# A change to a kernel

A Trainium2 kernel in raw Bass. Each change is traced through the code before it is run; then its result is given, and at the end why.

## The inputs

From the reference program:

~~~python
D_MODEL = 1024
BATCH = 1
SEQ = 1024
DEPTH = 1
CHUNK = 64
N_MIXERS = 3
PLE_DIM = 256
EPS = 1e-6
MLA_HEADS = 16
MLA_Q_LORA = 384
MLA_KV_LORA = 256
MLA_NOPE = 64
MLA_ROPE = 32
MLA_V = 64
MLA_WIDTH = MLA_HEADS * MLA_V
MLA_IN = MLA_Q_LORA + MLA_KV_LORA + MLA_ROPE + MLA_WIDTH
ROPE_THETA = 10000.0
Q_BLOCK = 128
CONV_WIDTH = 3
CONV_DIM = D_MODEL
CONV_IN = 4 * CONV_DIM
MLSTM_HEADS = 4
MLSTM_INNER = 2 * D_MODEL
MLSTM_DV = MLSTM_INNER // MLSTM_HEADS
MLSTM_DK = MLSTM_DV // 2
MLSTM_IN = 2 * MLSTM_HEADS * MLSTM_DK + 3 * MLSTM_INNER + 2 * MLSTM_HEADS
A_DK = 128
A_DV = 128
A_HEADS = D_MODEL // (2 * A_DV)
CONV_K = 4
B_DK = 128
B_DV = 128
B_HEADS = D_MODEL // (2 * B_DV)
ROPE_BASE = 10000.0
N_GROUPS = 8
EXPERTS_PER_GROUP = 8
N_EXPERTS = N_GROUPS * EXPERTS_PER_GROUP
TOP_K = 2
D_EXPERT = 256
A_QK = A_HEADS * A_DK
A_V = A_HEADS * A_DV
A_CONV = 2 * A_QK + A_V
B_QK = B_HEADS * B_DK
B_V = B_HEADS * B_DV
D_MIX = A_V + B_V
D_IN = sum(IN_SIZES)
def setup_inputs(seed=0):
    out = dict(first_inputs(seed))
    for name, value in second_inputs(seed + 1).items():
        if name != "x":
            out[name + "_2"] = value
    return out
def setup_inputs(seed=0):
    import zlib
    import numpy as np
    out = dict(_drawn_inputs(seed))
    spreads = {}
    factors = {'norm_g': 6.865,
     'mla_q_norm': 8.0,
     'mla_kv_norm': 8.0,
     'norm_a_2': 3.854,
     'norm_b_2': 4.569,
     'ffn_norm_2': 2.705,
     'final_norm_2': 2.879}
    for name, (base, spread) in spreads.items():
        noise = np.random.default_rng([zlib.crc32(name.encode()), seed]).standard_normal(out[name].shape)
        drawn = base * np.exp(spread * noise) if base else spread * noise
        out[name] = jnp.asarray(drawn.astype(out[name].dtype))
    for name, factor in factors.items():
        out[name] = (out[name] * factor).astype(out[name].dtype)
    return out
~~~

## The kernel

This version passes the check below. Parts that the changes do not touch are left out, as marked.

~~~python
import numpy as np
from contextlib import ExitStack
import concourse.bass as bass
from concourse import mybir
F32 = mybir.dt.float32
I32 = mybir.dt.int32
F32R = mybir.dt.float32r
ALU = mybir.AluOpType
ACT = mybir.ActivationFunctionType
AX = mybir.AxisListType
P = 128
D = 1024
S = 1024
T = S // P
KD = D // P
# ... lines 16 to 21 left out
BANK = 512
AH, BH, HD = 4, 4, 128
CONV_CH, TAPS = 3 * AH * HD, 4
# ... lines 25 to 61 left out
class Jobs:
    def __init__(self, base, banks, steps):
        self.banks, self.base = list(banks), dict((b, base[b]) for b in set(banks))
        for b in set(banks):
            base[b] += self.banks.count(b) * steps
    def before(self, j, t):
        b = self.banks[j]
        return t * self.banks.count(b) + (self.base[b] + self.banks[:j].count(b))
def build(nc, A, out):
    ctx = ExitStack()
    with ctx:
# ... lines 73 to 77 left out
        def dram(name, shape, dt=F32):
            return nc.dram_tensor(name, shape, dt, kind="Internal").ap()
        s_const = sem("const_in")
        s_alone = sem("register_waits")
        def wait(eng, semaphore, value):
            if not isinstance(value, int):
                eng.wait_ge(semaphore, value)
                if eng.engine in (mybir.EngineType.Pool, mybir.EngineType.SP):
                    eng.sem_inc(s_alone, 1)
            elif value > 0:
                eng.wait_ge(semaphore, value)
        ps = ctx.enter_context(nc.psum_tensor("ps", [P, 8, BANK], F32))
        bank_full = [sem(f"bank_full{b}") for b in range(8)]
        bank_free = [sem(f"bank_free{b}") for b in range(8)]
        base = [0] * 8
        def job_start(pe, jobs, j, t):
            b = jobs.banks[j]
            wait(pe, bank_free[b], jobs.before(j, t))
            return ps[:, b, :]
        def job_end(mm, jobs, j):
            mm.then_inc(bank_full[jobs.banks[j]], 1)
        def job_read(eng, jobs, j, t):
            b = jobs.banks[j]
            wait(eng, bank_full[b], jobs.before(j, t) + 1)
            return ps[:, b, :]
        def job_done(ins, jobs, j):
            ins.then_inc(bank_free[jobs.banks[j]], 1)
        def job_copied(pe, jobs, j, t):
            wait(pe, bank_free[jobs.banks[j]], jobs.before(j, t) + 1)
# ... lines 107 to 189 left out
        def setup_sp(sp):
            sp.dma_start(consts[:, :], A["c_table"]).then_inc(s_const, 16)
            sp.dma_start(x_in[0][:, :], A["x"][0, 0:P, :]).then_inc(s_xin[0], 16)
            at = ROWS["norm_g"][0]
            sp.dma_start(gain_rows[at:at + 8, :], A["norm_g"].rearrange("a (k p) -> (a k) p", p=P)).then_inc(s_small, 16)
            at = ROWS["q_norm"][0]
            sp.dma_start(gain_rows[at:at + 3, :], A["mla_q_norm"].rearrange("a (k p) -> (a k) p", p=P)).then_inc(s_small, 16)
            at = ROWS["kv_norm"][0]
            sp.dma_start(gain_rows[at:at + 2, :], A["mla_kv_norm"].rearrange("a (k p) -> (a k) p", p=P)).then_inc(s_small, 16)
            at = ROWS["attn_norm"][0]
            sp.dma_start(gain_rows[at:at + 8, :], A["attn_norm_2"].rearrange("a (k p) -> (a k) p", p=P)).then_inc(s_small, 16)
            at = ROWS["conv"][0]
            sp.dma_start(gain_rows[at:at + 48, :], A["conv_a_2"].rearrange("a k (c p) -> (a k c) p", p=P)).then_inc(s_small, 16)
            sp.dma_start(pos_i[:, :], A["positions"].rearrange("a (t p) -> p (a t)", p=P), allow_slow_non_contiguous=True).then_inc(s_small, 16)
# ... lines 204 to 206 left out
            sp.dma_start(w_q[:, :, :], A["mla_w_q_b"][0].rearrange("(k p) n -> p k n", p=P)).then_inc(s_wqkv, 16)
            sp.dma_start(w_kv[:, :, :], A["mla_w_kv_b"][0].rearrange("(k p) n -> p k n", p=P)).then_inc(s_wqkv, 16)
# ... lines 209 to 242 left out
        def two_stage(eng, step, tiles=T):
            step((0, 0, 0), None)
            with eng.Fori(0, (tiles - 2) // 2) as i:
                step((2 * i + 1, i, 1), (2 * i, i, 0))
                step((2 * i + 2, i + 1, 0), (2 * i + 1, i, 1))
            m = tiles // 2 - 1
            step((2 * m + 1, m, 1), (2 * m, m, 0))
            step(None, (2 * m + 1, m, 1))
        def three_stage(eng, step, tiles=T):
# ... lines 252 to 260 left out
        def a_sp(sp):
            def step(new, old):
                if new:
                    t, m, p = new
                    if not isinstance(t, int) or t > 0:
                        wait(sp, s_xsq, t - 1)
                        wait(sp, bank_full[1], (t - 1) * 2)
                        sp.dma_start(x_in[p][:, :], A["x"].rearrange("a (t p) n -> p (a t) n", p=P)[:, bass.ds(t, 1), :]
                                     .rearrange("p a n -> p (a n)")).then_inc(s_xin[p], 16)
# ... lines 270 to 366 left out
            def step(new, old):
                if new:
                    t, m, p = new
                    if isinstance(t, int) and t == 0:
                        v.wait_ge(s_cols, 2)
                    for j in range(2):
                        b = job_read(v, a_jobs, A_X + j, t)
                        ins = v.tensor_tensor(x_t[p][:, 4 * j:4 * j + 4, :], b.rearrange("p (k n) -> p k n", k=4),
                                              bc(gain("norm_g")[:, 4 * j:4 * j + 4], P), ALU.mult)
                        job_done(ins, a_jobs, A_X + j)
                if old:
                    t, m, p = old
                    for j, (k0, kn) in enumerate(((0, 3), (3, 2))):
                        b = job_read(v, a_jobs, A_C + j, t)
                        ins = v.tensor_tensor(lat_t[:, k0:k0 + kn, :], b[:, 0:kn * P].rearrange("p (k n) -> p k n", k=kn),
                                              bc(gain("q_norm" if j == 0 else "kv_norm"), P), ALU.mult)
                        job_done(ins, a_jobs, A_C + j)
                if new:
                    t, m, p = new
                    v.wait_ge(s_lat, 2 * t + 2)
                    v.tensor_tensor_reduce(junk_l[:, 0:LQ], lat[p][:, 0:LQ], lat[p][:, 0:LQ], 1.0 / LQ, 0.0, ALU.mult, ALU.add,
                                           ss_l[p][:, 0:1]).then_inc(s_lsq, 1)
                    v.tensor_tensor_reduce(junk_l[:, LQ:LQ + LKV], lat[p][:, LQ:LQ + LKV], lat[p][:, LQ:LQ + LKV], 1.0 / LKV, 0.0,
                                           ALU.mult, ALU.add, ss_l[p][:, 1:2]).then_inc(s_lsq, 1)
                if old:
                    t, m, p = old
                    wait(v, s_qst, 16 * t)
                    for g in range(4):
                        b = job_read(v, a_jobs, A_QT + g, t)
                        ins = v.tensor_copy(q_feat[:, 4 * g:4 * g + 4, :].rearrange("p h n -> p (h n)"), b[0:QK, :])
                        job_done(ins, a_jobs, A_QT + g)
# ... lines 398 to 404 left out
        def a_pool(pool):
            def step(new, old):
# ... lines 407 to 410 left out
                if old:
# ... lines 412 to 418 left out
                    for g in range(4):
                        wait(pool, bank_free[a_jobs.banks[A_Q + g]], a_jobs.before(A_Q + g, t) + 1)
# ... lines 421 to 435 left out
                    for g in range(4):
                        wait(pool, bank_free[a_jobs.banks[A_QT + g]], a_jobs.before(A_QT + g, t) + 1)
                    pool.dma_start(q_d[:, :, bass.ds(t * P, P)].rearrange("h d n -> d h n"), q_feat[:, :, :]).then_inc(s_qst, 16)
                    for g in range(4):
                        wait(pool, bank_free[a_jobs.banks[A_KT + g]], a_jobs.before(A_KT + g, t) + 1)
                    pool.dma_start(k_d[:, :, bass.ds(t * P, P)].rearrange("h d n -> d h n"), k_feat[:, :, :]).then_inc(s_kst, 16)
                if new:
                    t, m, p = new
                    for g in range(2):
                        wait(pool, bank_free[a_jobs.banks[A_U + 2 + g]], a_jobs.before(A_U + 2 + g, t) + 1)
                    pool.dma_start(sz_d[bass.ds(t * P, P), :], sz_out[p][:, :]).then_inc(s_szst[p], 16)
            two_stage(pool, step)
# ... lines 448 to 479 left out
        def att_sp(sp):
# ... lines 481 to 483 left out
            def head(h, m, p, prev):
                if not isinstance(h, int) or h >= 2:
                    wait(sp, bank_full[2], s_jobs.base[2] + 4 * (h - 1))
                sp.dma_start(q_s[p][:, :], q_d[bass.ds(h, 1), :, :].rearrange("h d n -> (h d) n")).then_inc(s_qin[p], 16)
                sp.dma_start(k_s[p][:, :], k_d[bass.ds(h, 1), :, :].rearrange("h d n -> (h d) n")).then_inc(s_kin[p], 16)
                if isinstance(h, int) and h == 0:
                    sp.dma_start(w_o[:, :, :], A["mla_w_out"][0].rearrange("(k p) n -> p k n", p=P)).then_inc(s_wo, 16)
                    sp.dma_start(w_g[:, :, :], A["ple_gate"][0].rearrange("(k p) n -> p k n", p=P)).then_inc(s_wg, 16)
                    sp.dma_start(w_p[:, :, :], A["ple_proj"][0].rearrange("(k p) n -> p k n", p=P)).then_inc(s_wp, 16)
            heads(sp, head, lambda: None)
        def att_pe(pe):
            def scores(h, m, p, i):
                b = s_jobs.banks[i]
                wait(pe, bank_free[b], s_jobs.before(i, h))
                n = (i + 1) * P
                for c in range(0, n, BANK):
                    cn = min(BANK, n - c)
                    mm = pe.matmul(ps[:, b + c // BANK, 0:cn], q_s[p][:, i * P:(i + 1) * P], k_s[p][:, c:c + cn], start=True, stop=True)
# ... lines 502 to 510 left out
            def values(h, i):
# ... lines 512 to 514 left out
                for k in range(i + 1):
                    mm = pe.matmul(b[:, 0:VD], prob_t[i % 2][:, k, :], v_all[:, k, bass.ds(h * VD, VD)], start=(k == 0), stop=(k == i))
# ... lines 517 to 535 left out
        def att_dve(v):
            def maxima(h, i):
                b = s_jobs.banks[i]
                v.wait_ge(bank_full[b], s_jobs.before(i, h) + 1)
# ... lines 540 to 544 left out
            def copies(h, i):
# ... lines 546 to 550 left out
                wait(v, bank_full[o_jobs.banks[i]], o_jobs.before(i, h))
# ... lines 552 to 554 left out
            def outputs(h, i):
# ... lines 556 to 559 left out
                ins = v.tensor_scalar(o_all[:, i, bass.ds(h * VD, VD)], b[:, 0:VD], rinv[i % 4], None, ALU.mult)
# ... lines 561 to 578 left out
        def att_act(act):
            def exps(h, i):
                b = s_jobs.banks[i]
# ... lines 582 to 586 left out
                act.sem_inc(bank_free[b], 1)
            def copies(h, i):
# ... lines 589 to 593 left out
                wait(act, bank_full[o_jobs.banks[i]], o_jobs.before(i, h))
# ... lines 595 to 607 left out
        def phase_a_end(pool):
            for b, n in a_ends.items():
                wait(pool, bank_free[b], n)
# ... lines 611 to 615 left out
        a_ends = {b: a_jobs.base[b] + a_jobs.banks.count(b) * T for b in set(a_jobs.banks)}
# ... lines 617 to 653 left out
        def b_sp(sp):
            wait(sp, bank_free[7], att_last)
            sp.dma_start(fn_row[:, :], A["final_norm"].partition_broadcast(P)).then_inc(s_fn, 16)
            def step(new, mid, old):
                if new:
                    t, m, p = new
                    later = not isinstance(t, int) or t >= 2
                    if later:
                        wait(sp, s_os, t - 1)
                    sp.dma_start(sz_in[p][:, :], sz_d[bass.ds(t * P, P), :]).then_inc(s_szin[p], 16)
                    if later:
                        wait(sp, bank_full[4], g_jobs.before(2, t) - 3)
                    sp.dma_start(ple_in[p][:, :], A["p"][0, 0, bass.ds(t * P, P), :]).then_inc(s_ple[p], 16)
                    if later:
                        wait(sp, s_x1st[p], 16 * m)
                        wait(sp, s_h, t - 1)
                    sp.dma_start(res[p][:, :], A["x"][0, bass.ds(t * P, P), :]).then_inc(s_res[p], 16)
            three_stage(sp, step)
        def b_pe(pe):
            def step(new, mid, old):
# ... lines 674 to 694 left out
                if new:
                    t, m, p = new
                    if isinstance(t, int) and t == 0:
# ... lines 698 to 702 left out
                    for j in range(2):
                        b = job_start(pe, f_jobs, 2 + j, t)
                        for k in range(KD):
                            mm = pe.matmul(b, o_t[:, k, :], w_o[:, k, j * BANK:(j + 1) * BANK], start=(k == 0), stop=(k == KD - 1))
                        job_end(mm, f_jobs, 2 + j)
                if mid:
# ... lines 709 to 711 left out
                    for j in range(2):
                        b = job_start(pe, g_jobs, 3 + j, t)
                        for k in range(KD):
                            mm = pe.matmul(b, res_t[:, k, :], w_g[:, k, j * BANK:(j + 1) * BANK], start=(k == 0), stop=(k == KD - 1))
                        job_end(mm, g_jobs, 3 + j)
                    for j in range(2):
                        b = job_start(pe, g_jobs, 5 + j, t)
                        for k in range(2):
                            mm = pe.matmul(b, ple_t[:, k, :], w_p[:, k, j * BANK:(j + 1) * BANK], start=(k == 0), stop=(k == 1))
# ... lines 721 to 730 left out
        def b_act(act):
            def step(new, mid, old):
                if new:
                    t, m, p = new
                    b = job_read(act, f_jobs, 0, t)
                    job_done(act.activation(o_t[:, 0:4, :].rearrange("p k n -> p (k n)"), b, ACT.Copy), f_jobs, 0)
                if mid:
                    t, m, p = mid
                    b = job_read(act, g_jobs, 0, t)
                    job_done(act.activation(res_t[:, 0:4, :].rearrange("p k n -> p (k n)"), b, ACT.Copy), g_jobs, 0)
                    b = job_read(act, g_jobs, 2, t)
                    job_done(act.activation(ple_t[:, :, :].rearrange("p k n -> p (k n)"), b[:, 0:2 * P], ACT.Copy), g_jobs, 2)
                if old:
                    t, m, p = old
                    act.wait_ge(s_x3, 4 * t + 4)
                    act.activation(junk_b[:, :], res[p][:, :], ACT.Square, accum_out=ss3).then_inc(s_sq3, 1)
                    act.wait_ge(s_x1, t + 1)
                    act.activation(junk_b[:, :], res[p][:, :], ACT.Square, accum_out=ss4).then_inc(s_sq4, 1)
                    act.wait_ge(s_rs4, 2 * t + 2)
                    act.activation(h_tok[p][:, :], res[p][:, :], ACT.Copy, scale=rs4).then_inc(s_h, 1)
                if new:
                    t, m, p = new
                    act.wait_ge(s_x2, 2 * t + 2)
                    act.activation(junk_b[:, :], res[p][:, :], ACT.Square, accum_out=ss2).then_inc(s_sq2, 1)
                if mid:
                    t, m, p = mid
                    act.wait_ge(s_rs2, 2 * t + 2)
                    for j in range(2):
                        b = job_read(act, g_jobs, 3 + j, t)
                        job_done(act.activation(gate[:, j * BANK:(j + 1) * BANK], b, ACT.Sigmoid, scale=rs2[p]), g_jobs, 3 + j)
            three_stage(act, step)
        def b_dve(v):
            def step(new, mid, old):
# ... lines 764 to 771 left out
                if old:
                    t, m, p = old
                    if isinstance(t, int) and t == 0:
# ... lines 775 to 777 left out
                if new:
                    t, m, p = new
                    v.wait_ge(s_res[p], 16 * m + 16)
                    for j in range(2):
                        b = job_read(v, f_jobs, 2 + j, t)
                        half = res[p][:, j * BANK:(j + 1) * BANK]
                        v.tensor_tensor(half, b, half, ALU.add).then_inc(s_x2, 1)
                        v.wait_ge(s_x2, 2 * t + j + 1)
                        v.sem_inc(bank_free[f_jobs.banks[2 + j]], 1)
                if mid:
                    t, m, p = mid
                    for j in range(2):
                        v.wait_ge(bank_free[g_jobs.banks[3 + j]], g_jobs.before(3 + j, t) + 1)
                        b = job_read(v, g_jobs, 5 + j, t)
                        half = gate[:, j * BANK:(j + 1) * BANK]
                        v.tensor_tensor(half, b, half, ALU.mult).then_inc(s_x3, 1)
                        v.wait_ge(s_x3, 4 * t + 2 * j + 1)
                        v.sem_inc(bank_free[g_jobs.banks[5 + j]], 1)
                        r = res[p][:, j * BANK:(j + 1) * BANK]
                        v.tensor_tensor(r, r, half, ALU.add).then_inc(s_x3, 1)
                if old:
                    t, m, p = old
                    for j in range(2):
                        b = job_read(v, h_jobs, j, t)
                        ins = v.tensor_tensor(h_t[:, 4 * j:4 * j + 4, bass.ds(t * P, P)], b.rearrange("p (k n) -> p k n", k=4),
# ... lines 803 to 805 left out
        def b_pool(pool):
            wait(pool, bank_free[6], o_jobs.base[6] + 4 * HEADS)
            wait(pool, bank_free[7], att_last)
            def step(new, mid, old):
                if new:
                    t, m, p = new
                    wait(pool, s_szin[p], 16 * m + 16)
                    if not isinstance(t, int) or t >= 2:
                        wait(pool, bank_full[1], f_jobs.before(1, t) - 1)
                    pool.tensor_tensor(o_s[p][:, :], o_all[:, bass.ds(t, 1), :].rearrange("p a n -> p (a n)"), sz_in[p][:, :],
                                       ALU.mult).then_inc(s_os, 1)
                if old:
                    t, m, p = old
                    wait(pool, s_sq3, t + 1)
                    rstd(pool, rs3, ms3, ss3, 1, s_rs3, 2 * t, 1.0 / D)
                    wait(pool, s_x1, t + 1)
                    pool.dma_start(x1_d[bass.ds(t * P, P), :], res[p][:, :]).then_inc(s_x1st[p], 16)
                    wait(pool, s_sq4, t + 1)
                    rstd(pool, rs4, ms4, ss4, 1, s_rs4, 2 * t, 1.0 / D)
                if new:
                    t, m, p = new
                    wait(pool, s_sq2, t + 1)
                    rstd(pool, rs2[p], ms2, ss2, 1, s_rs2, 2 * t, 1.0 / D)
            three_stage(pool, step)
        o = base0 + 32 * KB
        w_ch = [sb(f"w_ch{p}", [P, KD, P], o + 4 * KB * p) for p in range(2)]; o += 8 * KB
        w_tk = [sb(f"w_tk{p}", [P, KD, BANK], o + 16 * KB * p) for p in range(2)]; o += 32 * KB
        w_ba = sb("w_ba", [P, KD, 2 * AH], o); ba_lo = sb("ba_lo", [P, KD, 2 * AH], o, F32R); o += 256
        ba_hi = sb("ba_hi", [P, KD, 2 * AH], o, F32R); o += 256
        h_lo = sb("h_lo", [P, KD, S], base0, F32R)
        ch_lo = [sb(f"ch_lo{p}", [P, KD, P], base0 + 32 * KB + 4 * KB * p, F32R) for p in range(2)]
        tk_lo = [sb(f"tk_lo{p}", [P, KD, BANK], base0 + 40 * KB + 16 * KB * p, F32R) for p in range(2)]
        h_hi = sb("h_hi", [P, KD, S], o, F32R); o += 32 * KB
        ch_hi = [sb(f"ch_hi{p}", [P, KD, P], o + 4 * KB * p, F32R) for p in range(2)]; o += 8 * KB
        tk_hi = [sb(f"tk_hi{p}", [P, KD, BANK], o + 16 * KB * p, F32R) for p in range(2)]; o += 32 * KB
        conv_y = [sb(f"conv_y{p}", [P, S], o + 4 * KB * p) for p in range(2)]; o += 8 * KB
        conv_s = [sb(f"conv_s{p}", [P, S], o + 4 * KB * p) for p in range(2)]; o += 8 * KB
        conv_o = [sb(f"conv_o{p}", [P, T, P], o + 4 * KB * p) for p in range(2)]; o += 8 * KB
        tok_o = [sb(f"tok_o{q}", [P, BANK], o + 2 * KB * q) for q in range(4)]; o += 8 * KB
        assert base_off + o <= 229344, o
        C_GATE_A, C_B = CONV_CH, CONV_CH + BANK
        proj_d = dram("proj_d", (S, CONV_CH + 5 * BANK))
        W2_GA = CONV_CH
        W2_BA = W2_GA + AH * HD
        W2_B = W2_BA + 2 * AH
        c_jobs = Jobs(base, [0, 2], CONV_CH // P // 2)
        ct_jobs = Jobs(base, [4, 5, 6, 7], CONV_CH // P // 2)
        NCH = CONV_CH // P
        tk_jobs = Jobs(base, [0, 1, 2, 3, 4, 5, 6, 7], 5)
        ba_jobs = Jobs(base, [0], 1)
        s_wch = [sem(f"w_ch_in{p}") for p in range(2)]
        s_wtk = [sem(f"w_tk_in{p}") for p in range(2)]
        s_wba = sem("w_ba_in")
        s_high = sem("high_parts"); s_low = sem("low_parts")
        CONV_0, H_0, CONV, TOK_0, BA, TOK = 1, 2, KD + 1, KD + NCH + 1, KD + NCH + 2, KD + NCH + 2
        s_cy = sem("conv_taps")
        s_cs = sem("conv_silu")
        s_cst = [sem(f"conv_stored{p}") for p in range(2)]
        s_tst = [sem(f"tok_stored{q}") for q in range(4)]
        w2v = A["w_in_2"][0].rearrange("(k p) n -> p k n", p=P)
        def chunks(eng, chunk):
            with eng.Fori(0, 2) as i:
                chunk(2 * i, i, 0, i * (4 * BANK + 2 * AH), i * (4 * BANK), True)
                chunk(2 * i + 1, i, 1, (BANK + 2 * AH) + i * (2 * BANK), BANK + i * (2 * BANK), False)
            chunk(4, 2, 0, 2 * BANK + 2 * AH, 2 * BANK, False)
        def b_end(pool):
            for b in (6, 7):
                wait(pool, bank_free[b], h_jobs.base[b] + T)
# ... lines 874 to 879 left out
        def low(v, lo, x, hi):
            return v.tensor_tensor(lo, x, hi.bitcast(F32), ALU.subtract)
        def split_products(pe, out_, pairs, each=None):
            n = 0
            for i, (ah, al, bh, bl) in enumerate(pairs):
                if each:
                    pe.wait_ge(each[0], each[1] + i)
                for a, b_ in ((ah, bl), (al, bh), (ah, bh)):
                    mm = pe.matmul(out_, a, b_, start=(n == 0), stop=(n == 3 * len(pairs) - 1))
                    n += 1
            return mm
        def next_use(m, p):
            return (m, 1) if p == 0 else (m + 1, 0)
        def split_conv(eng, c, m, q):
            if eng.engine == mybir.EngineType.Activation:
                wait(eng, s_wch[q], 16 * m + 16)
                high(eng, flat(ch_hi[q][:, :, :]), flat(w_ch[q][:, :, :])).then_inc(s_high, 1)
            else:
                wait(eng, s_high, CONV_0 if isinstance(c, int) and c == 0 else CONV + c)
                low(eng, ch_lo[q][:, :, :], w_ch[q][:, :, :], ch_hi[q][:, :, :]).then_inc(s_low, 1)
        def split_tok(eng, n, m, q):
            if eng.engine == mybir.EngineType.Activation:
                wait(eng, s_wtk[q], 16 * m + 16)
                high(eng, flat(tk_hi[q][:, :, :]), flat(w_tk[q][:, :, :])).then_inc(s_high, 1)
            else:
                wait(eng, s_high, TOK_0 if isinstance(n, int) and n == 0 else TOK + n)
                low(eng, tk_lo[q][:, :, :], w_tk[q][:, :, :], tk_hi[q][:, :, :]).then_inc(s_low, 1)
# ... lines 907 to 927 stand in the diff
                    c, m, p = new
                    first = isinstance(c, int) and c == 0
                    wait(pe, s_low, CONV_0 if first else CONV + c)
                    b = c_jobs.banks[p]
                    wait(pe, bank_free[b], c_jobs.before(p, m))
                    for half in range(2):
                        cols = slice(half * BANK, (half + 1) * BANK)
                        mm = split_products(pe, ps[:, b + half, :], each=(s_low, H_0) if first else None, pairs=
                                            [(ch_hi[p][:, k, :], ch_lo[p][:, k, :], h_hi[:, k, cols], h_lo[:, k, cols]) for k in range(KD)])
                    mm.then_inc(bank_full[b], 1)
                if old:
                    c, m, p = old
                    pe.wait_ge(s_cs, c + 1)
                    for j in range(2):
                        b = job_start(pe, ct_jobs, 2 * p + j, m)
                        for k in range(4):
                            mm = pe.transpose(b[:, k * P:(k + 1) * P], conv_s[p][:, (4 * j + k) * P:(4 * j + k + 1) * P], ident)
                        job_end(mm, ct_jobs, 2 * p + j)
            for b in (6, 7):
                pe.wait_ge(bank_free[b], h_jobs.base[b] + T)
            two_stage(pe, step, NCH)
            def chunk(n, m, p, col, dst, silu):
                wait(pe, s_low, TOK + n)
                for t in range(T):
                    b = job_start(pe, tk_jobs, t, n)
                    toks = slice(t * P, (t + 1) * P)
                    mm = split_products(pe, b, [(h_hi[:, k, toks], h_lo[:, k, toks], tk_hi[p][:, k, :], tk_lo[p][:, k, :]) for k in range(KD)])
                    job_end(mm, tk_jobs, t)
            pe.wait_ge(bank_free[0], tk_jobs.base[0]); pe.wait_ge(bank_free[2], tk_jobs.base[2])
            chunks(pe, chunk)
            pe.wait_ge(s_low, BA)
            b = job_start(pe, ba_jobs, 0, 0)
            for t in range(T):
                toks = slice(t * P, (t + 1) * P)
                mm = split_products(pe, b[:, t * 2 * AH:(t + 1) * 2 * AH],
                                    [(h_hi[:, k, toks], h_lo[:, k, toks], ba_hi[:, k, :], ba_lo[:, k, :]) for k in range(KD)])
            job_end(mm, ba_jobs, 0)
        def c_act(act):
            def step(new, old):
                if new:
                    c, m, p = new
                    if not isinstance(c, int) or c + 1 < NCH:
                        split_conv(act, c + 1, *next_use(m, p))
                    b = c_jobs.banks[p]
                    act.wait_ge(bank_full[b], c_jobs.before(p, m) + 1)
                    pair = ps[:, b:b + 2, :].rearrange("p a n -> p (a n)")
                    act.activation(conv_y[p][:, :], pair, ACT.Copy, scale=gain("conv")[:, bass.ds(3 * NCH + c, 1)]).then_inc(s_cy, 1)
                    act.wait_ge(s_cy, 4 * c + 4)
                    act.activation(conv_s[p][:, :], conv_y[p][:, :], ACT.Silu).then_inc(s_cs, 1)
                if old:
                    c, m, p = old
                    wait(act, s_cst[p], 16 * m)
                    for j in range(2):
                        b = job_read(act, ct_jobs, 2 * p + j, m)
                        job_done(act.activation(conv_o[p][:, 4 * j:4 * j + 4, :].rearrange("p k n -> p (k n)"), b, ACT.Copy),
                                 ct_jobs, 2 * p + j)
# ... lines 984 to 987 left out
            two_stage(act, step, NCH)
# ... lines 989 to 991 left out
            def chunk(n, m, p, col, dst, silu):
                for t in range(0, T, 1 if silu else 2):
                    q = t % 4
                    uses = tok_uses(n, m, t, p)
                    wait(act, s_tst[q], 16 * uses)
                    b = job_read(act, tk_jobs, t, n)
                    job_done(act.activation(tok_o[q][:, :], b, ACT.Silu if silu else ACT.Copy), tk_jobs, t)
                    if t in (2, 3) and not (isinstance(n, int) and n == 4) and (silu == (t == 3)):
                        split_tok(act, n + 1, *next_use(m, p))
            chunks(act, chunk)
        def tok_uses(n, m, t, p):
            return 2 * n + t // 4
        def c_dve(v):
            def step(new, old):
                if new:
                    c, m, p = new
                    if not isinstance(c, int) or c + 1 < NCH:
                        split_conv(v, c + 1, *next_use(m, p))
                    b = c_jobs.banks[p]
                    pair = ps[:, b:b + 2, :].rearrange("p a n -> p (a n)")
                    for i in range(1, TAPS):
                        v.wait_ge(s_cy, 4 * c + i)
                        ins = v.scalar_tensor_tensor(conv_y[p][:, i:], pair[:, 0:S - i], gain("conv")[:, bass.ds((3 - i) * NCH + c, 1)],
                                                     conv_y[p][:, i:], ALU.mult, ALU.add)
                        ins.then_inc(s_cy, 1)
                    v.wait_ge(s_cy, 4 * c + 4)
                    v.sem_inc(bank_free[b], 1)
            v.wait_ge(s_phase, PH_B)
            split_conv(v, 0, 0, 0)
            for k in range(KD):
                v.wait_ge(s_high, H_0 + k)
                low(v, h_lo[:, k, :], h_t[:, k, :], h_hi[:, k, :]).then_inc(s_low, 1)
            two_stage(v, step, NCH)
            split_tok(v, 0, 0, 0)
            v.wait_ge(s_high, BA)
            low(v, ba_lo[:, :, :], w_ba[:, :, :], ba_hi[:, :, :]).then_inc(s_low, 1)
            def chunk(n, m, p, col, dst, silu):
                if not (isinstance(n, int) and n == 4):
                    split_tok(v, n + 1, *next_use(m, p))
                if silu:
                    return
                for t in range(1, T, 2):
                    q = t % 4
                    wait(v, s_tst[q], 16 * tok_uses(n, m, t, p))
                    b = job_read(v, tk_jobs, t, n)
                    job_done(v.tensor_copy(tok_o[q][:, :], b), tk_jobs, t)
            chunks(v, chunk)
# ... lines 1039 to 1056 stand in the diff
                wait(pool, s_tst[q], 16 * 10)
            wait(pool, bank_free[0], ba_jobs.base[0] + 1)
            pool.sem_inc(s_phase, 1)
        NA = AH * HD
        NL = GROUPS + EXPERTS
        o = base0
        w_o2 = sb("w_o2", [P, KD, D], o); o += 32 * KB
        w_r = sb("w_r", [P, KD, NL], o); o += KD * NL * 4
        logits = sb("logits", [P, T, NL], o); o += T * NL * 4
        route_at = o
        gates = sb("gates", [P, 16, T * AH], o); o += 2 * KB
        qkv_in = [sb(f"qkv_in{p}", [P, 3 * NA], o + 6 * KB * p) for p in range(2)]; o += 12 * KB
        tk_in = [sb(f"tk_in{p}", [P, 5, BANK], o + 10 * KB * p) for p in range(2)]; o += 20 * KB
        rot = sb("rot", [P, T, HD], o); o += 4 * KB
        gate_rows = sb("gate_rows", [P, 2, AH], o); o += 32
        gain_ab = sb("gain_ab", [P, 8], o); o += 32
        stat_d = sb("stat_d", [P, 64], o); o += 256
        def heads4(name, n=1, h=4):
            nonlocal o
            r = [sb(f"{name}{q}", [P, h, HD], o + h * 512 * q) for q in range(n)]
            o += h * 512 * n
            return r if n > 1 else r[0]
        k_t, q_t, u_fin, attn_t, v_b, k_d2 = (heads4(x, 2) for x in ("k_t", "q_t", "u_fin", "attn_t", "v_b", "k_d2"))
        x_lev = heads4("x_lev", 2)
        qk_n = heads4("qk_n", 1, 8)
        squares = heads4("squares", 1, 8)
# ... lines 1083 to 1096 left out
        def col(n, w=8):
            return stat_d[:, n:n + w]
        ss_qk, ms_qk, rs_qk = col(0), col(8), col(16)
        ss_o, ms_o, rs_o = col(24), col(32), col(40)
        ss_x4, ms_x4, rs_x4 = col(48, 1), col(49, 1), col(50, 1)
        class Count:
# ... lines 1103 to 1107 left out
            def wait(self, eng, name, t):
                if not isinstance(t, int) or t >= 0:
                    wait(eng, self.sem, t * len(self.names) + (self.names.index(name) + 1))
        (G_BETA, G_EA, G_X, G_NX, G_E, G_SP, G_G, G_GC, G_GL, G_D, G_EGC, G_EKD, G_EGL, G_NBE) = range(14)
        gs = lambda i: gates[:, i, :]
        gt = lambda i, t: gates[:, i, t * AH:(t + 1) * AH]
# ... lines 1114 to 1123 left out
        LEV = 7
# ... lines 1125 to 1152 left out
        def begin(pe, job, t):
            b, use = place[job, t]
            wait(pe, bank_free[b], use)
            return ps[:, b, :]
        def filled(mm, job, t):
            mm.then_inc(bank_full[place[job, t][0]], 1)
        def full(eng, job, t):
            if t >= 0:
                wait(eng, bank_full[place[job, t][0]], place[job, t][1] + 1)
# ... lines 1162 to 1164 left out
        def freed(ins, job, t):
            ins.then_inc(bank_free[place[job, t][0]], 1)
        def copied(eng, job, t):
            if t >= 0:
                wait(eng, bank_free[place[job, t][0]], place[job, t][1] + 1)
# ... lines 1170 to 1174 left out
        def d0_sp(sp):
            wait(sp, s_phase, PH_C)
            sp.dma_start(gate_rows[:, 0, :], A["a_log_2"][0].partition_broadcast(P)).then_inc(s_din, 16)
            sp.dma_start(gate_rows[:, 1, :], A["dt_bias_2"][0].partition_broadcast(P)).then_inc(s_din, 16)
            load_qkv(sp, 0)
            sp.dma_start(rot[:, :, :], A["c_rot"].rearrange("(t p) n -> p t n", p=P)).then_inc(s_din, 16)
            load_tk(sp, 0)
            load_qkv(sp, 1)
            sp.dma_start(gain_ab[:, 0:1], A["norm_a_2"].rearrange("a p -> p a"), allow_slow_non_contiguous=True).then_inc(s_gab, 16)
            sp.dma_start(gain_ab[:, 1:1 + BH], A["norm_b_2"].rearrange("a (h p) -> p (a h)", p=P), allow_slow_non_contiguous=True).then_inc(s_gab, 16)
            sp.dma_start(w_o2[:, :, :], A["w_out_2"][0].rearrange("(k p) n -> p k n", p=P)).then_inc(s_wo2, 16)
            sp.dma_start(w_r[:, :, 0:GROUPS], A["w_router_group_2"][0].rearrange("(p k) n -> p k n", p=P)).then_inc(s_wr, 16)
            sp.dma_start(w_r[:, :, GROUPS:], A["w_router_expert_2"][0].rearrange("(p k) n -> p k n", p=P)).then_inc(s_wr, 16)
            sp.dma_start(fg_row[:, :], A["ffn_norm_2"][0].partition_broadcast(P)).then_inc(s_fg, 16)
            load_tk(sp, 1)
        def load_qkv(sp, t):
            sp.dma_start(qkv_in[t % 2][:, :], proj_d[t * P:(t + 1) * P, 0:3 * NA]).then_inc(s_ldA[t % 2], 16)
        def load_tk(sp, t):
            sp.dma_start(tk_in[t % 2][:, :, :].rearrange("p a n -> p (a n)"), proj_d[t * P:(t + 1) * P, 3 * NA:]).then_inc(s_ldB[t % 2], 16)
# ... lines 1194 to 1221 left out
        def d0_act(act):
            g3 = lambda i: gs(i).rearrange("p (t h) -> p t h", t=T)
            act.wait_ge(s_phase, PH_C)
            act.activation(g3(G_BETA), ba[:, :, 0:AH], ACT.Sigmoid).then_inc(s_gact, 1)
            act.wait_ge(s_din, 48)
            act.activation(gates[:, G_EA, 0:AH], gate_rows[:, 0, :], ACT.Exp).then_inc(s_gact, 1)
# ... lines 1228 to 1235 left out
        def d0_dve(v):
# ... lines 1237 to 1245 left out
            link(v.tensor_tensor(g3(G_X), ba[:, :, AH:], bc1(gate_rows[:, 1, :], T), ALU.add))
# ... lines 1247 to 1252 left out
            link(v.scalar_tensor_tensor(g3(G_G), g3(G_SP), -1.0, bc1(gates[:, G_EA, 0:AH], T), ALU.mult, ALU.mult))
            b = job_read(v, gc_jobs, 0, 0)
            link(v.tensor_copy(gates[:, G_GC:G_GC + 2, :].rearrange("p a n -> p (a n)"), b[:, 0:2 * T * AH]))
# ... lines 1256 to 1260 left out
        def d0_pe(pe):
            pe.wait_ge(s_gdve, 6)
            b = job_start(pe, gc_jobs, 0, 0)
            pe.matmul(b[:, 0:T * AH], tri, gs(G_G), start=True, stop=True)
            job_end(pe.matmul(b[:, T * AH:2 * T * AH], ones, gs(G_G), start=True, stop=True), gc_jobs, 0)
# ... lines 1266 to 1275 left out
        def d_pe(pe):
# ... lines 1277 to 1281 left out
            def turn4(job, t, src):
                b = begin(pe, job, t)
                for h in range(4):
                    mm = pe.transpose(b[:, h * HD:(h + 1) * HD], src[:, h, :], ident)
# ... lines 1286 to 1354 left out
            def project(t, j, ks):
# ... lines 1356 to 1362 left out
                for k in ks:
                    mm = pe.matmul(b, mix_t[:, k, :], w_o2[:, k, j * BANK:(j + 1) * BANK], start=(k == 0), stop=(k == KD - 1))
                if ks[-1] == KD - 1:
                    filled(mm, job, t)
            def l_turn(j):
                def piece(t):
                    dve_l.wait(pe, "hn", t)
                    turn4(f"H{j}", t, q4(hn[:, j * BANK:(j + 1) * BANK]))
# ... lines 1371 to 1389 left out
        def d_act(act):
            def copy(job, t, dst):
                b = read(act, job, t)
                freed(act.activation(flat4(dst), b, ACT.Copy), job, t)
            def head_squares(src, sums, n=8):
                for h in range(n):
                    ins = act.activation(squares[:, h, :], src(h), ACT.Square, accum_out=sums[:, h:h + 1])
# ... lines 1397 to 1423 left out
            def gains(i):
                def piece(t):
# ... lines 1426 to 1431 left out
                    g = 0 if k < AH else 1 + k - AH
# ... lines 1433 to 1447 left out
        def d_dve(v):
# ... lines 1449 to 1474 left out
            def level_ut(s):
                def piece(t):
                    b = read(v, f"U{s}", t)
                    copied(v, "X0" if s == 1 else f"U{s - 1}", t)
                    dst = u_w if s < LEV - 1 else u_fin[t % 2]
                    freed(v.tensor_tensor(dst[:, :, :], u_w[:, :, :], q4(b), ALU.subtract), f"U{s}", t)
# ... lines 1481 to 1519 left out
            def add_half(j):
                def piece(t):
                    loaded(v, s_res2, t)
                    half = res2[t % 2][:, j * BANK:(j + 1) * BANK]
# ... lines 1524 to 1829 left out
        def moe_sp(sp):
# ... lines 1831 to 1852 left out
            def body(b, i, j):
                wait(sp, bank_full[2], m_jobs.base[2] + b - (NB - 1))
                load_gu(b, j)
                wait(sp, bank_full[5], m_jobs.base[5] + b - (NB - 1))
                load_d(b, j)
            blocks(sp, first, body, lambda end: None, start=NB)
        def moe_pe(pe):
            bf = lambda b_: bank_free[b_]
            def turn(b, p):
                for j in range(2):
# ... lines 1863 to 1865 left out
                    mm.then_inc(bank_full[j], 1)
            def gate_up(b, m, p):
# ... lines 1868 to 1876 left out
                mm.then_inc(bank_full[2], 1)
            def turn_act(b):
# ... lines 1879 to 1882 left out
                mm.then_inc(bank_full[3], 1)
            def down(b, wd):
                pe.wait_ge(bf(3), m_jobs.base[3] + b + 1)
                for j in range(2):
# ... lines 1887 to 1891 left out
                    mm.then_inc(bank_full[4 + j], 1)
# ... lines 1893 to 1913 left out
        def moe_act(act):
            def half_rows(b):
                act.wait_ge(bank_full[0], m_jobs.base[0] + b + 1)
                act.activation(rows_t[:, 0:4, :].rearrange("p k n -> p (k n)"), ps[:, 0, :], ACT.Copy).then_inc(bank_free[0], 1)
            def silu(b):
                act.wait_ge(bank_full[2], m_jobs.base[2] + b + 1)
                act.activation(act_g[:, :], ps[:, 2, 0:DE], ACT.Silu).then_inc(s_actg, 1)
            def turned(b):
                act.wait_ge(bank_full[3], m_jobs.base[3] + b + 1)
                act.activation(act_tt[:, :, :].rearrange("p k n -> p (k n)"), ps[:, 3, 0:DE], ACT.Copy).then_inc(bank_free[3], 1)
            def y_half(b, mult, p):
                act.wait_ge(bank_full[4], m_jobs.base[4] + b + 1)
                wait(act, s_sct[p], mult)
                act.activation(y_out[p][:, 0:BANK], ps[:, 4, :], ACT.Copy).then_inc(bank_free[4], 1)
# ... lines 1928 to 1942 left out
        def moe_dve(v):
            def half_rows(b):
                v.wait_ge(bank_full[1], m_jobs.base[1] + b + 1)
                v.tensor_copy(rows_t[:, 4:8, :].rearrange("p k n -> p (k n)"), ps[:, 1, :]).then_inc(bank_free[1], 1)
            def product(b):
# ... lines 1948 to 1952 left out
                v.sem_inc(bank_free[2], 1)
            def y_half(b, mult, p):
                v.wait_ge(bank_full[5], m_jobs.base[5] + b + 1)
                wait(v, s_sct[p], mult)
                v.tensor_copy(y_out[p][:, BANK:], ps[:, 5, :]).then_inc(bank_free[5], 1)
# ... lines 1958 to 1970 left out
        def moe_pool(pool):
            def gather(b, p):
                pool.tensor_copy(gidx[p][:, :], src_i[:, bass.ds(b, 1)]).then_inc(s_gi, 1)
# ... lines 1974 to 1977 left out
            def scatter(b, p):
                pool.tensor_copy(sidx[p][:, :], asg_i[:, bass.ds(b, 1)]).then_inc(s_si, 1)
                wait(pool, s_si, b + 1)
                for j in (4, 5):
                    wait(pool, bank_free[j], m_jobs.base[j] + b + 1)
# ... lines 1983 to 1989 left out
            def body(b, i, j):
                wait(pool, bank_full[1], m_jobs.base[1] + b)
# ... lines 1992 to 2021 left out
        def f_sp(sp):
            wait(sp, s_phase, PH_M)
            sp.dma_start(fn2[:, :], A["final_norm_2"].partition_broadcast(P)).then_inc(s_fn2, 16)
            def load(t, p):
                sp.dma_start(xf[p][:, :], x4_d[bass.ds(t * P, P), :]).then_inc(s_xf[p], 16)
                sp.dma_start(yf[p][:, :, :], y_d[bass.ds(t * 2 * P, 2 * P), :].rearrange("(p k) n -> p k n", k=2)).then_inc(s_yf[p], 16)
            load(0, 0)
            load(1, 1)
            def store(t, p):
                dve_f.wait(sp, "out", t)
                sp.dma_start(out[0, bass.ds(t * P, P), :], outf[p][:, :]).then_inc(s_out[p], 16)
# ... lines 2033 to 2130 left out
def kernel(**inputs):
# ... lines 2132 to 2136 left out
    A = {name: nc.dram_tensor(name, a.shape, mybir.dt.from_np(a.dtype), kind="ExternalInput").ap()
# ... lines 2138 to 2142 left out
~~~

## The check

Each version is built for the chip and then run in the instruction-level simulator with its race detector on. The run must end, and the outputs must be finite and agree with the reference within bounds. A version can fail by a data race, a semaphore race, a deadlock, NaN or inf, wrong values, a read of memory that it has not written, or a refusal by the build. The simulator fills memory that was never written with NaN and refuses most reads of bytes that still belong to an earlier tile.

## Change 1, to the kernel above

~~~diff
--- before.py
+++ after.py
@@ -907,21 +907,28 @@
         def c_sp(sp):
             wait(sp, s_phase, PH_B)
             sp.dma_start(w_ba[:, :, :], w2v[:, :, W2_BA:W2_B], allow_slow_non_contiguous=True).then_inc(s_wba, 16)
-            def step(new, old):
-                if new:
-                    c, m, p = new
-                    if not isinstance(c, int) or c >= 2:
-                        wait(sp, bank_full[c_jobs.banks[p]], c_jobs.before(p, m))
-                    sp.dma_start(w_ch[p][:, :, :], w2v[:, :, bass.ds(c * P, P)]).then_inc(s_wch[p], 16)
-            two_stage(sp, step, NCH)
-            def chunk(n, m, p, col, dst, silu):
-                if p == 0:
-                    wait(sp, bank_full[7], tk_jobs.base[7] + n - 1)
-                else:
-                    wait(sp, bank_full[7], tk_jobs.base[7] + n - 1)
-                src = A["w_in_2"][0].rearrange("(k p) n -> p k n", p=P)
-                sp.dma_start(w_tk[p][:, :, :], src[:, :, bass.ds(W2_GA + col, BANK)]).then_inc(s_wtk[p], 16)
-            chunks(sp, chunk)
+            for n in range(2):
+                load_tok(sp, n)
+            for c in range(NCH + 2):
+                p = c % 2
+                if c < NCH:
+                    if c >= 2:
+                        wait(sp, bank_full[c_jobs.banks[p]], c_jobs.before(p, c // 2))
+                    sp.dma_start(w_ch[p][:, :, :], w2v[:, :, c * P:(c + 1) * P]).then_inc(s_wch[p], 16)
+                if c >= 2:
+                    for j in range(2):
+                        wait(sp, bank_free[ct_jobs.banks[2 * p + j]], ct_jobs.before(2 * p + j, c // 2 - 1) + 1)
+                    sp.dma_start(proj_d[:, (c - 2) * P:(c - 1) * P].rearrange("(t p) n -> p t n", p=P), conv_o[p][:, :, :]).then_inc(s_cst[p], 16)
+            for n in range(5):
+                for t in range(T):
+                    wait(sp, bank_free[tk_jobs.banks[t]], tk_jobs.before(t, n) + 1)
+                    sp.dma_start(proj_d[t * P:(t + 1) * P, C_GATE_A + TOK_AT[n][1]:C_GATE_A + TOK_AT[n][1] + BANK], tok_o[t % 4][:, :]).then_inc(s_tst[t % 4], 16)
+                if n + 2 < 5:
+                    load_tok(sp, n + 2)
+        TOK_AT = [(0, 0), (BANK + 2 * AH, BANK), (4 * BANK + 2 * AH, 4 * BANK), (3 * BANK + 2 * AH, 3 * BANK), (2 * BANK + 2 * AH, 2 * BANK)]
+        def load_tok(sp, n):
+            col = W2_GA + TOK_AT[n][0]
+            sp.dma_start(w_tk[n % 2][:, :, :], w2v[:, :, col:col + BANK]).then_inc(s_wtk[n % 2], 16)
         def c_pe(pe):
             def step(new, old):
                 if new:
@@ -1039,18 +1046,6 @@
             b = job_read(v, ba_jobs, 0, 0)
             job_done(v.tensor_copy(ba[:, :, :].rearrange("p t n -> p (t n)"), b[:, 0:T * 2 * AH]), ba_jobs, 0)
         def c_pool(pool):
-            def step(new, old):
-                if old:
-                    c, m, p = old
-                    for j in range(2):
-                        wait(pool, bank_free[ct_jobs.banks[2 * p + j]], ct_jobs.before(2 * p + j, m) + 1)
-                    pool.dma_start(proj_d[:, bass.ds(c * P, P)].rearrange("(t p) n -> p t n", p=P), conv_o[p][:, :, :]).then_inc(s_cst[p], 16)
-            two_stage(pool, step, NCH)
-            def chunk(n, m, p, col, dst, silu):
-                for t in range(T):
-                    wait(pool, bank_free[tk_jobs.banks[t]], tk_jobs.before(t, n) + 1)
-                    pool.dma_start(proj_d[t * P:(t + 1) * P, bass.ds(C_GATE_A + dst, BANK)], tok_o[t % 4][:, :]).then_inc(s_tst[t % 4], 16)
-            chunks(pool, chunk)
             for p in range(2):
                 wait(pool, s_cst[p], 16 * NCH // 2)
             for q in range(4):
~~~

### Trace

1. Hunks, in order.
   - `c_sp`: the looped w_ch and w_tk loads are replaced by straight-line code on SP. w_tk loads 0 and 1 now come first. The conv loop then runs c = 0..13, with w_ch loads and conv_o → proj_d stores. The token loop has n = 0..4 and t = 0..7, with tok_o → proj_d stores and w_tk loads 2..4. Semaphores: s_wtk, s_wch, s_cst, s_tst, bank_full[0] and [2], bank_free[0..7].
   - New names `TOK_AT` and `load_tok`.
   - `c_pool`: both store loops are gone; the final waits and the `s_phase` increment stay.

2. New names. `TOK_AT` and `load_tok` are bound in `build` after `def c_sp`. `d0_sp` likewise calls `load_qkv` and `load_tk` below its own definition, so program bodies run after the definitions and the closure finds the names. Operands are fp32 on both sides with no cast, so HWDGE is legal, and SP needs no register.

3. Does the table give the old columns? Old `chunks`:
   - n=0: col 0, dst 0.
   - n=1 (i=0): BANK+2AH, dst BANK.
   - n=2 (i=1): 4·BANK+2AH, dst 4·BANK.
   - n=3 (i=1): BANK+2AH+2·BANK = 3·BANK+2AH, dst 3·BANK.
   - n=4: 2·BANK+2AH, dst 2·BANK.

   `TOK_AT` lists these five pairs in that order. Buffer n%2 equals the old p. The load adds W2_GA and the store adds C_GATE_A, as before. The addresses are equal.

4. Early w_tk loads. The old load n waited `bank_full[7]` at `tk_jobs.base[7] + n - 1`, so loads 0 and 1 came near the end of the conv. They now follow only `wait(sp, s_phase, PH_B)`. Does anything live in those bytes during the conv? w_tk starts at base0+32K+8K = base0+40K and ends at base0+72K. w_ch and ch_lo occupy 32K–40K and h_lo occupies 0–32K. w_ba, h_hi, ch_hi, tk_hi, conv_y, conv_s, conv_o and tok_o follow from 72K up. Only tk_lo shares the bytes, and `split_tok` writes it after the high part has been taken from w_tk. No conv-phase buffer collides.

   h_t is a phase-B tensor still read at the start of phase C (`low(v, h_lo[:, k, :], h_t[:, k, :], ...)`). Its placement is in lines left out. The layout starts at `o = base0 + 32 * KB`, and lo tensors lie on their sources (ch_lo on w_ch, tk_lo on w_tk). With h_lo at base0, this fits h_t being the 32 KiB at base0, below w_tk. Other phase-B buffers are gated by PH_B. Pool waits there for the last h_jobs copies on banks 6 and 7; the remaining lines of `b_end` are left out. The unprinted remainder is a residual uncertainty, not a finding.

5. Conv loads against PE. At c=2, SP waits `bank_full[0]` ≥ base+1, meaning conv chunk 0's last matmul, then overwrites w_ch[0] (= ch_lo[0]). At c=3 it waits bank_full[2] ≥ base+1. At c=11 it waits bank_full[2] ≥ base+5, chunk 9. The values match the old m = c//2. Matmuls complete in program order by the Trainium skill's TensorE page, so the increment on the last one covers every read of ch_lo. The low part preceded them through `s_low`, and the ACT high read preceded that through `s_high`.

6. Could the single SP queue deadlock in the conv? At c=2, after load 2, SP waits bank_free[4] and [5] for chunk 0 (`before(0,0)+1`). ACT frees them in the step with new=1, old=0. That step first runs `split_conv(act, 2, ...)`, which needs load 2, already issued. It then needs conv 1 from PE, whose load 1 is out, and chunk 1's taps from DVE. PE's new=1 runs before its transposes of chunk 0, which need `s_cs` ≥ 1, given by ACT's earlier step. No load 3 is required.

   In the middle, c=7: load 7 waits on conv 5. Store 5 then waits for the copies in ACT's step new=6, which needs load 7. Load 7 precedes that wait, so no cycle arises. Had the store come before the load, this would have locked.

   At the end, c=12 stores chunk 10 with `before(0,5)+1` and c=13 stores chunk 11. ACT's last copies follow new=11 and have no further load to wait for. The conv phase closes.

7. conv_o reuse. ACT, before copying old chunk c, waits `s_cst[p]` ≥ 16·m. For chunk 2 this is 16, the store of chunk 0. SP issues that store at c=2, before any wait on chunk 2's copies. Store 2 is issued only after those copies, hence after store 0 landed, so two stores never fill s_cst[0] together. The DMA warning about shared counts is met. Each s_cst gets six stores = 96, and Pool waits 16·12//2 = 96.

8. Token reuse of w_tk. Load 2 follows all eight `bank_free` waits of chunk 0. Those copies waited on `bank_full`, so every matmul on tk_lo[0] is done, bank 7's included. Load 3 follows chunk 1 and load 4 follows chunk 2. This is stricter than the old bank_full[7] wait. s_wtk[0] receives loads 0, 2 and 4, each after the previous consumer has finished. ACT's waits at 16, 32 and 48 cannot be met by a mixture.

9. Can the token phase lock? ACT in chunk 0, after t=3, splits chunk 1; load 1 was issued at the top. In chunk 1, after t=2, it splits chunk 2. Load 2 comes once chunk 0's copies are done, and chunk 0 is all ACT (`silu`), finished before ACT enters chunk 1. DVE's odd copies of chunk 1 come after its low of chunk 2, which needs that ACT split and load 2; both are available.

   SP meanwhile waits for chunk 1, t=1. ACT at t=2 of chunk 1 needs store n=0, t=6, already issued. Chunk 3: ACT's t=2 splits chunk 4, whose load follows chunk 2's copies, another all-ACT chunk. Chunk 2: ACT splits chunk 3 after t=3, and load 3 follows chunk 1's copies, including DVE's odd ones. DVE reaches those after split 2, which needs nothing from chunk 2. Chunk 4 needs no new load. No cycle.

10. tok_o. The writer waits s_tst[t%4] ≥ 16·(2n + t//4). For n=1, t=5 this is 48 on q=1: stores (0,1), (0,5), (1,1). SP issues (1,1) on bank_free[1] alone in its turn, before (1,5). SP waits only for lower or equal t of the same chunk, in order. The last total per q is 10·16 = 160, the number Pool waits for.

11. What Pool loses. The removed bank_free waits have moved to SP with their stores. Pool still waits for every store's completion and for `ba_jobs` before `s_phase`. Each store carries SP's waits, so PH_C still follows all copies and matmuls, and `load_qkv` reads proj_d only after PH_C. Issue order on SP is not used for any read after write.

12. Queue limits. A conv store moves 128·8 runs of 512 bytes, about 64 write descriptors per engine over 16 engines plus completion, far below 65,535. Token stores and w_tk loads have 2 KiB runs. Nothing for the build to refuse is visible.

13. Weighing. No cycle, no short wait and no wrong address was found. The riskiest new access is the w_tk load right after PH_B, at base0+40K. `wait(sp, s_phase, PH_B)` orders it, and `tk_lo` at the same offset is the only phase-C sharer. The second risk, SP holding a load behind a store, closes because each w_ch load precedes the store wait for chunk c-2. The forecast is a pass, with some doubt left for the unprinted layout and `b_end` lines.

Verdict before the run: it passes the check (chance of passing: 88 in 100).

### Result

The version passed the check.

## Why change 1 passed

A near version deadlocked:

~~~text
DeadlockException: Deadlock detected!
simulate(): machine quiescent with 7 timeline(s) still parked — deadlock:
  Core 0: SP waits for ACT, ACT waits for SP.
  The program has branches, so an instruction said to be still to come may never run.
  Core 0: SP is stuck at I-471 (EventSemaphore, just after kernel.py:915): bank_free4 (Sem114) is 152 and must be >= 153. ACT I-7774 (Activation, kernel.py:991) would add 1, but comes 8 instructions after I-7747, where ACT is stuck; 40 more instructions would add to it.
[cut]
~~~

From that version to this one:

~~~diff
--- before.py
+++ after.py
@@ -908,18 +908,16 @@
             wait(sp, s_phase, PH_B)
             sp.dma_start(w_ba[:, :, :], w2v[:, :, W2_BA:W2_B], allow_slow_non_contiguous=True).then_inc(s_wba, 16)
-            def step(new, old):
-                if new:
-                    c, m, p = new
-                    if not isinstance(c, int) or c >= 2:
-                        wait(sp, bank_full[c_jobs.banks[p]], c_jobs.before(p, m))
-                    sp.dma_start(w_ch[p][:, :, :], w2v[:, :, bass.ds(c * P, P)]).then_inc(s_wch[p], 16)
-                if old:
-                    c, m, p = old
-                    for j in range(2):
-                        wait(sp, bank_free[ct_jobs.banks[2 * p + j]], ct_jobs.before(2 * p + j, m) + 1)
-                    sp.dma_start(proj_d[:, bass.ds(c * P, P)].rearrange("(t p) n -> p t n", p=P), conv_o[p][:, :, :]).then_inc(s_cst[p], 16)
             for n in range(2):
                 load_tok(sp, n)
-            two_stage(sp, step, NCH)
+            for c in range(NCH + 2):
+                p = c % 2
+                if c < NCH:
+                    if c >= 2:
+                        wait(sp, bank_full[c_jobs.banks[p]], c_jobs.before(p, c // 2))
+                    sp.dma_start(w_ch[p][:, :, :], w2v[:, :, c * P:(c + 1) * P]).then_inc(s_wch[p], 16)
+                if c >= 2:
+                    for j in range(2):
+                        wait(sp, bank_free[ct_jobs.banks[2 * p + j]], ct_jobs.before(2 * p + j, c // 2 - 1) + 1)
+                    sp.dma_start(proj_d[:, (c - 2) * P:(c - 1) * P].rearrange("(t p) n -> p t n", p=P), conv_o[p][:, :, :]).then_inc(s_cst[p], 16)
             for n in range(5):
                 for t in range(T):
~~~

The riskiest point is one SP queue carrying both w_ch loads and conv_o stores. ACT's step for new chunk c first calls `split_conv(act, c + 1, ...)`, which waits on `s_wch` for load c+1, and only later copies chunk c-1 and raises its bank_free. So SP must issue load c+1 before it waits for the copies of chunk c-1. The straight loop does this: at index c it issues load c, then `if c >= 2:` waits for chunk c-2. At c=2, load 2 is out before the wait on banks 4 and 5.

The near version used `two_stage(sp, step, NCH)`. Its second step issues load 1, then waits for chunk 0's copies, with load 2 still behind that wait. ACT needs load 2 to reach those copies. The message shows this circle: "SP waits for ACT, ACT waits for SP", with bank_free4 at 152 needing 153, and I-7774 eight instructions beyond where ACT is stuck, I-7747. That I-7747 is the `s_wch` wait, and that the chunk is 0, is likely; the cut message does not name either.

In the token part, `load_tok(sp, n + 2)` is likewise issued before SP's waits on chunk n + 1, the chunk in which ACT needs that load. The rule comes from the code: each queue runs in order, so a load must precede any wait that depends on it.

On a chip. No chip run of this version is shown, and a pass in the simulator leaves that open.

The trace in hindsight. The forecast was right. Step 6 decided it: it runs c=2 and c=7 and states "Had the store come before the load, this would have locked", which is the circle the near version met through its one-chunk lag. Step 9 closes the same question for the token loads, and steps 7, 8 and 10 close buffer reuse. Recounted: six conv stores give 96, ten token stores per semaphore give 160, and n=1, t=5 waits for 48. Step 4 rested on a guess about where h_t lies and on left-out `b_end` lines; the pass settles that doubt for the simulator only.

To carry over. When stores move onto the queue that also issues loads, check that each load a consumer needs before releasing a store is issued ahead of that store's wait; count the lag between load index and store index against the consumer's prefetch.
